# A change to a kernel

A Trainium2 kernel in Tile. Each change is traced through the code before it is run; then its result is given, and at the end why.

## The inputs

From the reference program:

~~~python
D_MODEL = 1024
BATCH = 1
SEQ = 1024
DEPTH = 2
DEC_BATCH = 8
DEC_SEQ = 4
PAST_LEN = 8192
PAGE_SIZE = 128
N_AB_LAYERS = (DEPTH + 1) // 2
N_C_LAYERS = DEPTH // 2
S5_WIDTH = D_MODEL // 2
S5_GROUP_CH = 16
S5_GROUPS = S5_WIDTH // S5_GROUP_CH
S5_STATE = 64
RET_HEADS = 4
RET_DK = (D_MODEL // 2) // RET_HEADS
RET_DV = RET_DK
RET_QK = RET_HEADS * RET_DK
RET_WIDTH = RET_HEADS * RET_DV
RET_CHUNK = 128
HG_EXPAND = 128
HG_HEADS = D_MODEL // HG_EXPAND
HG_DK = HG_EXPAND
HG_DV = D_MODEL // HG_HEADS
HG_QF = HG_HEADS * HG_DK
HG_WIDTH = HG_HEADS * HG_DV
HG_CHUNK = 16
D_FF = 2816
CONV_W = 3
AB_IN = S5_WIDTH + 2 * RET_QK + 2 * RET_WIDTH
C_IN = 2 * HG_QF + 2 * HG_WIDTH
NORM_EPS = 1e-6
ROPE_BASE = 10000.0
kernel_name = 'hybrid_s5_retention_hgrn2_convffn_step'
F32 = jnp.float32
~~~

The reference program's inputs, by name, type and shape:

~~~text
x_prompt: float32 [1, 1024, 1024]
x_sample: float32 [8, 4, 1024]
state_s5_re: float32 [1, 8, 32, 64]
state_s5_im: float32 [1, 8, 32, 64]
state_ret: float32 [1, 8, 4, 128, 128]
state_hgrn: float32 [1, 8, 8, 128, 128]
state_ffn_conv: float32 [2, 8, 2, 2816]
pos_sample: int32 [8]
norm_mix: float32 [2, 1024]
norm_ffn: float32 [2, 1024]
norm_final: float32 [1024]
w_in_ab: float32 [1, 1024, 2560]
s5_lam_re: float32 [1, 32, 64]
s5_lam_im: float32 [1, 32, 64]
s5_log_dt: float32 [1, 32]
s5_b_re: float32 [1, 32, 64, 16]
s5_b_im: float32 [1, 32, 64, 16]
s5_c_re: float32 [1, 32, 16, 64]
s5_c_im: float32 [1, 32, 16, 64]
s5_d: float32 [1, 32, 16]
s5_glu_w: float32 [1, 512, 512]
s5_glu_b: float32 [1, 512]
w_out_ab: float32 [1, 1024, 1024]
w_in_c: float32 [1, 1024, 4096]
hg_lb_logits: float32 [2, 1024]
hg_norm_w: float32 [1, 128]
w_out_c: float32 [1, 1024, 1024]
ffn_w_gate: float32 [2, 1024, 2816]
ffn_w_up: float32 [2, 1024, 2816]
ffn_conv_w: float32 [2, 3, 2816]
ffn_conv_b: float32 [2, 2816]
ffn_w_down: float32 [2, 2816, 1024]
~~~

## The kernel

This version passes the check below. Parts that the changes do not touch are left out, as marked.

~~~python
import math
from contextlib import ExitStack
import numpy as np
import concourse.bass as bass
import concourse.tile as tile
from concourse import mybir
from concourse._compat import with_exitstack
F32 = mybir.dt.float32
F32R = mybir.dt.float32r
I32 = mybir.dt.int32
U8 = mybir.dt.uint8
AF = mybir.ActivationFunctionType
OP = mybir.AluOpType
PSUM = bass.MemoryType.PSUM
DRAM = bass.MemoryType.DRAM
D = 1024
SEQ = 1024
NB, TS = 8, 4
NS = NB * TS
NT = SEQ + NS
KD = D // 128
CH = ((0, 384), (384, 768), (768, NT))
# ... lines 23 to 25 left out
_CUTS = [0] + list(range(NF % GRP or GRP, NF + 1, GRP))
GROUPS = [list(range(a, b)) for a, b in zip(_CUTS, _CUTS[1:])]
RH, HH = 4, 8
SG, SH, SP, ST = 32, 16, 64, 8
NCK = SEQ // ST
EPS = 1e-6
MAGIC = 12582912.0
# ... lines 33 to 39 stand in the diff
     "c1": 0.6, "c2": 0.5, "c3": 0.6, "c4": 0.5, "t0": 3.4}
def _layout(table, items):
    at = 0
    for name, n in items:
        table[name] = (at, at + n)
        at += n
    return at
NVEC = _layout(VEC, [("nm0", 8), ("nm1", 8), ("nf0", 8), ("nf1", 8), ("nl", 8), ("glub", 4),
# ... lines 48 to 51 left out
def _pieces(x, bits):
    out = []
    for b in bits:
        m, e = math.frexp(x)
        p = math.ldexp(math.floor(m * 2 ** b), e - b)
        out.append(p)
        x -= p
    return out + [x]
class Trunk:
    def __init__(self, ctx, tc, I, O):
        self.tc, self.nc, self.I, self.O = tc, tc.nc, I, O
        nc = self.nc
        self.const = ctx.enter_context(tc.tile_pool(name="const", bufs=1))
        self.arena = ctx.enter_context(tc.tile_pool(name="arena", bufs=24))
        self.wp = ctx.enter_context(tc.tile_pool(name="wp", bufs=2))
        self.psp = ctx.enter_context(tc.tile_pool(name="psp", bufs=4, space=PSUM))
# ... lines 68 to 73 left out
        self.now = 0.0
# ... lines 75 to 85 left out
        self.sacc = self.const.tile([128, NT], F32, name="sacc")
        self.rstd = self.const.tile([128, NT], F32, name="rstd")
    def nm(self, s):
        self.uid += 1
        return f"{s}_{self.uid}"
    def v(self, name, i=None):
        a, b = VEC[name]
        return self.vec[:, a:b] if i is None else self.vec[:, a + i:a + i + 1]
    def c(self, name, i=None):
        a, b = CST[name]
        return self.cst[:, a:b] if i is None else self.cst[:, a + i:a + i + 1]
    def row(self, s, dt=F32):
        return self.arena.tile([128, NT], dt, tag="row", name=self.nm(s))
    def acc(self):
        return self.psp.tile([128, 384], F32, tag="acc", name=self.nm("acc"), bufs=4)
    def misc(self, shape=(128, 512)):
        return self.psp.tile(list(shape), F32, tag="misc", name=self.nm("misc"), bufs=4)
    def tmp(self, s="t", dt=F32):
# ... lines 104 to 113 stand in the diff
            s = slice(c, c + 512)
            nc.sync.dma_start(raw, ap[:, s])
            def conv(raw=raw, s=s, eng=self.lo_eng):
                nc.scalar.activation(hi[:, s], raw, AF.Copy)
                eng.tensor_tensor(lo[:, s], raw, hi[:, s].bitcast(F32), OP.subtract)
            todo.append(conv)
        return (hi, lo), todo
    def at(self, dt, fn):
        self.seq += 1
        self.side.append(((self.now if self.base is None else self.base) + dt, self.seq, fn))
        self.side.sort(key=lambda x: x[:2])
    def tick(self, w=1.0):
        self.now += w
        self.run_side(self.now)
    def chain(self, t, steps):
        for dt, fn in steps:
            t += dt
            self.at(t, fn)
    def flush(self):
        self.run_side(None)
    def run_side(self, until):
        while self.side and (until is None or self.side[0][0] <= until):
            self.base, _, fn = self.side.pop(0)
            fn()
        self.base = None
    def run_jobs(self):
        jobs = self.jobs
        wj = [i for i, j in enumerate(jobs) if j[1] is not None]
        got, nxt = {}, 0
        def begin():
            nonlocal nxt
            if nxt < len(wj):
                got[wj[nxt]] = self.fetch(jobs[wj[nxt]][1], jobs[wj[nxt]][2])
# ... lines 147 to 149 left out
        def drain(todo):
            while todo:
                todo.pop(0)()
        self.begin, self.drain = begin, drain
        for i, (fn, ap, n) in enumerate(jobs):
            if ap is None:
                fn()
# ... lines 157 to 159 left out
            w, todo = got.pop(i)
            drain(todo)
            if nxt < len(wj) and not got:
                td = begin()
                for t in (0.7, 1.1):
                    self.at(t, lambda td=td: td and td.pop(0)())
            fn(w)
        self.jobs = []
    def mm1(self, ps, w, act, k, o, c0, c1, first, last):
        hi, lo = w
        ah, al = act[k]
        for p, (a, b) in enumerate(((hi, ah), (hi, al), (lo, ah))):
            self.nc.tensor.matmul(ps[:, :c1 - c0], a[:, o:o + 128], b[:, c0:c1],
                                  start=first and p == 0, stop=last and p == 2)
    def mm(self, ps, w, act, ks, off, c0, c1):
        n = len(ks)
        for i, k in enumerate(ks):
            self.mm1(ps, w, act, k, off + 128 * i, c0, c1, i == 0, i == n - 1)
            if i == n // 2 - 1:
                self.tick(n / (2 * KD))
    def dense(self, w, act, evac, ks=range(KD), off=0, chunks=range(len(CH))):
        for ci in chunks:
            c0, c1 = CH[ci]
            ps = self.acc()
# ... lines 184 to 207 stand in the diff
        self.rms3(a, b, ps)
        self.nc.vector.tensor_tensor(self.rstd[:, c0:c1], a, b, OP.mult)
    def rms1(self, ones, sq):
        nc = self.nc
        n = sq.shape[1]
        ps = self.misc()[:, :n]
        nc.tensor.matmul(ps, ones, sq, start=True, stop=True)
        nc.scalar.preload_act_table_set("natural_log_exp_and_others")
        nc.scalar.activation(sq, ps, AF.Ln, bias=self.eps)
        return sq, self.tmp("rb")[:, :n], ps
    def rms2(self, a, b, ps):
        self.nc.scalar.activation(a, a, AF.Exp, scale=-0.5)
        self.nc.scalar.activation(b, a, AF.Square)
    def rms3(self, a, b, ps):
# ... lines 222 to 232 stand in the diff
        nc = self.nc
        nc.vector.tensor_scalar(out, x, scale, MAGIC, OP.mult, OP.add)
        nc.vector.tensor_scalar(out, out, MAGIC, None, OP.subtract)
    def exp(self, out, x, n):
        nc = self.nc
        a, b, c, d = (self.tmp("ex")[:, :n] for i in range(4))
        ti = self.tmp("exi", I32)[:, :n]
        nc.vector.tensor_scalar(a, x, -87.0, 88.0, OP.max, OP.min)
        nc.vector.tensor_scalar(b, a, 1.0 / math.log(2.0), MAGIC, OP.mult, OP.add)
        nc.vector.tensor_scalar(c, b, MAGIC, None, OP.subtract)
# ... lines 243 to 252 left out
    def sincos(self, sin, cos, a, n):
        nc = self.nc
        k, kh, r, m = (self.tmp("sc")[:, :n] for i in range(4))
# ... lines 256 to 260 left out
        nc.vector.tensor_tensor(k, k, kh, OP.subtract)
        src = a
        for p in pcs:
            for q in (kh, k):
                nc.vector.scalar_tensor_tensor(r, q, -p, src, OP.mult, OP.add)
                src = r
# ... lines 267 to 277 left out
    def layer0(self):
        tc, nc, I, O = self.tc, self.nc, self.I, self.O
        es = ExitStack()
        hx, yret = {}, {}
        self.uD = [self.dram.tile([128, ST * 136], F32, name=f"uD{r}") for r in range(4)]
        self.yD = [self.dram.tile([128, ST * 136], F32, name=f"yD{r}") for r in range(4)]
        def start():
            self.lo_eng = nc.gpsimd
            self.tp = es.enter_context(tc.tile_pool(name="tpA", bufs=TPA))
            self.hp = es.enter_context(tc.tile_pool(name="hpA", bufs=2))
# ... lines 288 to 295 stand in the diff
                    nc.sync.dma_start(xt[k], I["x"][k])
            def w_in(rt):
                hi, lo = (self.wp.tile([128, 1024], F32R, tag=t, name=self.nm(t)) for t in ("whi", "wlo"))
                W.append((hi, lo))
                for c in range(0, 1024, 512):
                    raw = self.wp.tile([128, 512], F32, tag="raw", name=self.nm("raw"))
                    nc.sync.dma_start(raw, I["w_ab"][rt][:, c:c + 512])
                    yield
                    nc.vector.tensor_copy(hi[:, c:c + 512], raw)
                    nc.gpsimd.tensor_tensor(lo[:, c:c + 512], raw, hi[:, c:c + 512].bitcast(F32), OP.subtract)
                    yield
            w0, w1 = w_in(0), w_in(1)
            next(w0)
            x_in(0)
            next(w1)
# ... lines 311 to 318 stand in the diff
                    next(w1)
                    x_in(3, 4, 5, 6, 7)
                    nc.sync.dma_start(self.cst, I["cst"])
# ... lines 322 to 353 stand in the diff
            self.u_store(us, rt)
            u_work(rt)
            if rt == 3:
                t, n = P["scan0"], P["scan"]
                for c in range(0, NCK, 2):
                    self.at(t + n * c / NCK, lambda c=c: self.s5_scan(c, c + 2))
# ... lines 360 to 368 stand in the diff
                self.v_tile(w, hx, R)
                self.retention(h, R, yret, P["retL"] if h == RH - 1 else P["ret"])
            self.job(lambda w, R=R: self.rot_tile(w, hx, R, "q"), I["w_ab"][4 + h])
            self.job(lambda w, R=R: self.rot_tile(w, hx, R, "k"), I["w_ab"][8 + h])
            self.job(v_job, I["w_ab"][12 + h])
        es2 = ExitStack()
        gy, gs, ys, X, hn = {}, {}, {}, {}, {}
        def open2():
            self.flush()
# ... lines 378 to 381 left out
            for h in range(RH):
                ys[4 + h] = tuple(self.pp.tile([128, NT], F32R, tag="p", name=self.nm("ys")) for _ in range(2))
                if h < RH - 1:
                    self.at(0.3 + 0.7 * h, lambda h=h: self.split(yret[h], 0, NT, ys[4 + h]))
        def open3():
            for m in range(KD):
                X[m] = self.row("x")
                nc.sync.dma_start(X[m], I["x"][m])
            for r in range(4):
                yl = self.pp.tile([128, NT], F32, tag="p", name=self.nm("yl"))
                d = self.yD[r].rearrange("p (j c) -> p j c", c=136)
                nc.sync.dma_start(yl[:, :SEQ].rearrange("p (j c) -> p j c", j=ST), d[:, :, 8:136])
                nc.sync.dma_start(yl[:, SEQ:].rearrange("p (t b) -> p t b", t=TS), d[:, 0:TS, 0:8])
                gy[r] = self.row("gy")
                gs[r] = (self.row("gh", F32R), self.row("gl", F32R))
                self.at(0.5 + 1.0 * r, lambda r=r, yl=yl: gelu(r, yl))
        def gelu(r, yl):
            nc.scalar.activation(gy[r][:, :SEQ].rearrange("p (c j) -> p j c", j=ST),
                                 yl[:, :SEQ].rearrange("p (j c) -> p j c", j=ST), AF.Gelu_apprx_tanh)
            nc.scalar.activation(gy[r][:, SEQ:].rearrange("p (b t) -> p t b", t=TS),
                                 yl[:, SEQ:].rearrange("p (t b) -> p t b", t=TS), AF.Gelu_apprx_tanh)
            self.at(0.7, lambda: self.split(gy[r], 0, NT, gs[r]))
        for h in range(RH):
            if h == RH - 1:
                self.job(open2)
            self.job(lambda w, h=h: self.gate_tile(w, hx, yret[h], ys.get(4 + h)), I["w_ab"][16 + h])
        self.job(open3)
        def half(w, ks, mp, last):
            for i in range(2):
                m = 2 * mp + i
                def evac(ci, ps, c0, c1, m=m):
                    nc.vector.tensor_tensor(X[m][:, c0:c1], ps, X[m][:, c0:c1], OP.add)
                    if last:
                        self.prep_chunk(m, X[m][:, c0:c1], c0, c1, hn, "nf0")
                self.dense(w, ys, evac, ks=ks, off=512 * i)
        def glu(w, mp):
            for i in range(2):
                m = 2 * mp + i
                ys[m] = tuple(self.pp.tile([128, NT], F32R, tag="p", name=self.nm("ys")) for _ in range(2))
                def evac(ci, ps, c0, c1, m=m):
                    t = self.tmp("sg")
# ... lines 423 to 425 left out
                    self.split(t[:, :n], c0, c1, ys[m])
                self.dense(w, gs, evac, ks=range(4), off=512 * i)
        for mp in range(4):
            self.job(lambda w, mp=mp: half(w, range(4, 8), mp, False), I["w_oab"][4 + mp])
        for mp in range(2):
            self.job(lambda w, mp=mp: glu(w, mp), I["w_glu"][mp])
        for mp in range(4):
            self.job(lambda w, mp=mp: half(w, range(4), mp, True), I["w_oab"][mp])
        self.job(lambda: es2.close())
        return X, hn
    def out_tile(self, w, ys, m, xsrc, X, hn, wname):
        nc = self.nc
        X[m] = self.row("x")
        nc.sync.dma_start(X[m], xsrc)
        def evac(ci, ps, c0, c1):
# ... lines 441 to 452 stand in the diff
                                    ps[:, n:].rearrange("p (b t) -> p t b", t=TS),
                                    self.rstd[:, SEQ:].rearrange("p (b t) -> p t b", t=TS), OP.mult)
    def u_tile(self, w, hx, us, chunks):
        self.dense(w, hx, lambda ci, ps, c0, c1: self.u_evac(us, ps, c0, c1), chunks=chunks)
    def u_store(self, us, rt):
        nc = self.nc
        up = us[:, :SEQ].rearrange("p (j c) -> p j c", j=ST)
        d = self.uD[rt].rearrange("p (j c) -> p j c", c=136)
        sm = us[:, SEQ:].rearrange("p (t b) -> p t b", t=TS)
        for j0, o, os_ in ((0, 8, 0), (4, 0, 128)):
            nc.sync.dma_start(d[:, j0:j0 + 4, o:o + 128], up[:, j0:j0 + 4])
            nc.sync.dma_start(d[:, j0:j0 + 4, os_:os_ + NB], sm)
    def s5_setup(self):
        nc, sp = self.nc, self.s5
        n = SG
        def small(s):
            return sp.tile([128, n], F32, name=s, tag=s)
# ... lines 470 to 478 stand in the diff
        ar, ai = self.ar, self.ai
        nc.vector.memset(ar[:, :, 0], 1.0)
        nc.vector.memset(ai[:, :, 0], 0.0)
# ... lines 482 to 487 stand in the diff
            yr = ar[:, :, k:k + 1].to_broadcast([128, SG, k])
            yi = ai[:, :, k:k + 1].to_broadcast([128, SG, k])
            a, b = ta[:, :, :k], tb[:, :, :k]
            nc.vector.tensor_tensor(a, xr, yr, OP.mult)
            nc.vector.tensor_tensor(b, xi, yi, OP.mult)
            nc.vector.tensor_tensor(ar[:, :, k + 1:2 * k + 1], a, b, OP.subtract)
            nc.vector.tensor_tensor(a, xr, yi, OP.mult)
            nc.vector.tensor_tensor(b, xi, yr, OP.mult)
            nc.vector.tensor_tensor(ai[:, :, k + 1:2 * k + 1], a, b, OP.add)
# ... lines 497 to 502 stand in the diff
        nc.vector.tensor_tensor(den, lre, lre, OP.mult)
        nc.vector.tensor_tensor(t, lim, lim, OP.mult)
        nc.vector.tensor_tensor(den, den, t, OP.add)
        nc.vector.reciprocal(den, den)
        nc.vector.tensor_tensor(fr, nr, lre, OP.mult)
        nc.vector.tensor_tensor(t, ni, lim, OP.mult)
        nc.vector.tensor_tensor(fr, fr, t, OP.add)
        nc.vector.tensor_tensor(fr, fr, den, OP.mult)
        nc.vector.tensor_tensor(fi, ni, lre, OP.mult)
# ... lines 512 to 517 stand in the diff
        self.nai4 = small("s_nai4")
        lo, hi = slice(0, 64), slice(64, 128)
        nc.vector.tensor_scalar(self.nfi, fi, -1.0, None, OP.mult)
        nc.vector.tensor_copy(self.fis[lo], self.nfi[lo])
        nc.vector.tensor_copy(self.fis[hi], fi[hi])
        nc.vector.tensor_scalar(self.frs[lo], fr[lo], -1.0, None, OP.mult)
        nc.vector.tensor_copy(self.frs[hi], fr[hi])
        nc.vector.tensor_scalar(self.nai, ai[:, :, 8], -1.0, None, OP.mult)
        nc.vector.tensor_scalar(self.nai4, ai[:, :, 4], -1.0, None, OP.mult)
        self.sall = sp.tile([128, SG, 137], F32, name="sall")
# ... lines 528 to 533 stand in the diff
            tz = sp.tile([128, 2, 128], F32, name=f"tz{i}")
            nc.gpsimd.memset(bz, 0.0)
            nc.gpsimd.memset(tz, 0.0)
            self.zb.append((bz, tz))
        nc.gpsimd.tensor_copy(self.sall[:, :, 0:8], self.xs)
    def u_load(self, u):
# ... lines 540 to 543 left out
        src = self.uD[u // 2][64 * (u % 2):64 * (u % 2) + 64].rearrange("(g h) c -> h g c", h=SH)
        for j in range(ST):
            o = 0 if j < 4 else 8
            nc.sync.dma_start(t[16 * j:16 * j + 16, :, o:o + 136], src[:, :, 136 * j:136 * j + 136])
# ... lines 548 to 567 left out
    def s5_x(self, u, t, dt):
        nc = self.nc
        ld = {}
        def pair(p):
            if p == 0:
                ld["bc"] = self.bc(u)
            bc = ld["bc"]
            g = 4 * u + 2 * p
            b1 = self.s5.tile([128, 2, SH], F32, tag="b1", name=self.nm("b1"), bufs=2)
            b2 = self.s5.tile([128, 2, SH], F32, tag="b2", name=self.nm("b2"), bufs=2)
            self.bst(bc, g, 2, b1, self.fr, self.fis, False)
            self.bst(bc, g, 2, b2, self.frs, self.nfi, True)
            va, vb = self.tmp("va"), self.tmp("vb")
            va4 = va[:, :256].rearrange("p (g j h) -> p g j h", g=2, h=SH)
            vb4 = vb[:, :256].rearrange("p (g j h) -> p g j h", g=2, h=SH)
            for i in range(2):
                sh = [128, ST, SH]
                nc.gpsimd.tensor_tensor(va4[:, i], b1[:, i, None, :].to_broadcast(sh),
                                        self.ar[:, g + i, 7::-1][:, :, None].to_broadcast(sh), OP.mult)
                nc.gpsimd.tensor_tensor(vb4[:, i], b2[:, i, None, :].to_broadcast(sh),
                                        self.ai[:, g + i, 7::-1][:, :, None].to_broadcast(sh), OP.mult)
            nc.gpsimd.tensor_tensor(va[:, :256], va[:, :256], vb[:, :256], OP.add)
            self.at(P["x1"], lambda: turn(p, va))
        def turn(p, va):
            if p == 0:
                ld["ut"] = self.u_load(u)
            pt = self.misc()
            vt = self.tmp("vt")
            for i in range(2):
                nc.tensor.transpose(pt[:, 128 * i:128 * i + 128], va[:, 128 * i:128 * i + 128], self.ident)
            nc.scalar.activation(vt[:, :256], pt[:, :256], AF.Copy)
            self.at(P["x2"], lambda: prod(p, vt))
        def prod(p, vt):
            G = slice(4 * u + 2 * p, 4 * u + 2 * p + 2)
            ut = ld["ut"]
            px = self.misc()
            for i in range(2):
                nc.tensor.matmul(px[:, 136 * i:136 * i + 136], vt[:, 128 * i:128 * i + 128],
                                 ut[:, 2 * p + i, 8:144], start=True, stop=True)
            pv = px[:, :272].rearrange("p (g c) -> p g c", g=2)
            nc.scalar.activation(self.sall[:, G, 9:137], pv[:, :, 0:128], AF.Copy)
            nc.vector.tensor_copy(self.xs[:, G, :], pv[:, :, 128:136])
        for p in range(2):
            self.at(t + p * dt, lambda p=p: pair(p))
    def s5_scan(self, c0, c1):
        nc, sp = self.nc, self.s5
        lo, hi = slice(0, 64), slice(64, 128)
        A, B, N = self.ar[:, :, 8], self.ai[:, :, 8], self.nai
        if c0 == 0:
            ar, ai, na = self.ar[:, :, 4:5], self.ai[:, :, 4:5], self.nai4[:, :, None]
            s = self.sall[:, :, 0:8]
            t2 = self.tmp("s_t2")[:, :SG * NB].rearrange("p (g b) -> p g b", b=NB)
            sh = [64, SG, NB]
            nc.vector.tensor_tensor(t2[hi], s[lo], ai[lo].to_broadcast(sh), OP.mult)
            nc.vector.tensor_tensor(t2[lo], s[hi], na[hi].to_broadcast(sh), OP.mult)
# ... lines 623 to 625 left out
            nc.sync.dma_start(self.O["s5s"], self.xs)
        for c in range(c0, c1):
# ... lines 628 to 631 left out
            nc.vector.tensor_tensor(t2[hi], s[lo], B[lo], OP.mult)
            nc.vector.tensor_tensor(t2[lo], s[hi], N[hi], OP.mult)
# ... lines 634 to 636 left out
        if c1 == NCK:
            f = sp.tile([128, SG], F32, name="s_fin")
            nc.gpsimd.tensor_copy(f, self.sall[:, :, 136])
            nc.sync.dma_start(self.O["s5p"], f)
    def s5_y(self, u, t, dt):
        nc, sp = self.nc, self.s5
        ld = {}
        def pair(p):
# ... lines 645 to 653 left out
            ca, cb = self.tmp("ca"), self.tmp("cb")
# ... lines 655 to 667 left out
            self.at(P["y1"], lambda: toep(p, bz3, t3, ca3))
        def toep(p, bz3, t3, ca3):
            if p == 0:
                ld["ut"] = self.u_load(u)
            pt = self.misc()
# ... lines 673 to 677 left out
            for q in range(4):
                s = slice(32 * q, 32 * q + 32)
                nc.scalar.activation(t3[s, :, 32 * q:128], p3[s, :, 0:128 - 32 * q], AF.Copy)
            self.at(P["y2"], lambda: prod(p, ca3, t3))
# ... lines 682 to 790 left out
    def retention(self, h, R, yret, span):
# ... lines 792 to 802 left out
        def first(n):
            c = slice(128 * n, 128 * n + 128)
            ps = self.misc()
            nc.tensor.matmul(ps[:, 0:128], k[:, c], q[:, c], start=True, stop=True)
            nc.tensor.transpose(ps[:, 128:256], k[:, c], self.ident)
            sT = self.hp.tile([128, 128], F32, tag="sT", name=self.nm("sT"), bufs=3)
            kt = self.hp.tile([128, 128], F32, tag="kt", name=self.nm("kt"), bufs=3)
            nc.vector.tensor_tensor(sT, ps[:, 0:128], dec, OP.mult)
            nc.scalar.activation(kt, ps[:, 128:256], AF.Copy, scale=self.c("kdec", h))
            qd = None
            if n:
                qd = self.hp.tile([128, 128], F32, tag="qd", name=self.nm("qd"), bufs=3)
                nc.gpsimd.tensor_tensor(qd, q[:, c], qdec, OP.mult)
            st[n] = sT, kt, qd
        def second(n):
# ... lines 818 to 829 left out
            nc.scalar.activation(o[:, 128 * n:128 * n + 128], po[:, 0:128], AF.Copy)
            R["S"] = S2
            if n == SEQ // 128 - 1:
                nc.sync.dma_start(self.O["ret"][h][:, 0], S2)
        def sample0():
            st["ld"] = self.sample_load(self.I["st_ret"][h])
        def sample1():
            ps = self.misc()
# ... lines 838 to 846 left out
        def sample2():
            sT, qd, ks = st["s"]
            st["po"] = self.misc()
# ... lines 850 to 852 left out
        def sample3(hf):
            sT, qd, ks = st["s"]
            self.sample_kv(st["ld"][hf], hf, ks, float(gam ** TS), self.O["ret"][h][:, 1:9], qd, st["po"])
            if hf:
                nc.scalar.activation(o[:, sc], st["po"][:, 0:NS], AF.Copy)
        u = span / 10.0
        lag = P["lagA"]
        for n in range(SEQ // 128):
            self.at(1.4 + u * n, lambda n=n: first(n))
            self.at(1.4 + u * n + lag, lambda n=n: second(n))
        t = 1.4 + 4.5 * u
        self.chain(t, [(0.0, sample0), (0.0, sample1), (lag, sample2), (P["kv"], lambda: sample3(1))])
        self.at(max(1.4 + 7 * u + lag, t + lag + P["kv"]) + 0.1, lambda: self.head_norm(o, None))
    def head_norm(self, o, wcol):
        nc = self.nc
        def squares():
            st["f"] = []
            for c0, c1 in CH:
                sq = self.tmp("nsq")[:, :c1 - c0]
                nc.scalar.activation(sq, o[:, c0:c1], AF.Square)
                st["f"].append(sq)
        def means():
            st["r"] = [self.rms1(self.ones_h, sq) for sq in st["f"]]
# ... lines 876 to 882 left out
        def scale():
            for (c0, c1), (a, b, ps) in zip(CH, st["r"]):
                oc = o[:, c0:c1]
                if wcol is None:
# ... lines 887 to 890 left out
        self.chain(0.0, [(0.0, squares), (P["n1"], means), (P["n2"], est), (P["n3"], newton), (P["n4"], scale)])
    def gate_tile(self, w, hx, y, pair=None):
        nc = self.nc
        def evac(ci, ps, c0, c1):
            n = c1 - c0
            t = self.tmp("gt")
            nc.vector.tensor_tensor(t[:, :n], ps, self.rstd[:, c0:c1], OP.mult)
            nc.scalar.activation(t[:, :n], t[:, :n], AF.Silu)
            nc.gpsimd.tensor_tensor(y[:, c0:c1], y[:, c0:c1], t[:, :n], OP.mult)
            if pair is not None:
                self.split(y[:, c0:c1], c0, c1, pair)
        self.dense(w, hx, evac)
    def ffn(self, l, X, hx, wname, X_dst):
        tc, nc, I, O = self.tc, self.nc, self.I, self.O
        es = ExitStack()
        hn = {}
        H = {}
# ... lines 908 to 913 left out
        self.job(start)
# ... lines 915 to 917 left out
        def gate(w, m):
            prev = [None]
            def evac(ci, ps, c0, c1):
                n = c1 - c0
                last = c1 > SEQ
                npr = min(c1, SEQ) - c0
# ... lines 924 to 928 left out
                nc.vector.tensor_tensor(ext[:, 2:2 + npr], ps[:, :npr], self.rstd[:, c0:c0 + npr], OP.mult)
                ln = npr
                if last:
                    e = ext[:, 2 + npr:2 + npr + 6 * NB].rearrange("p (b s) -> p b s", s=6)
                    nc.gpsimd.tensor_copy(e[:, :, 0:2], self.stc[:, m])
                    nc.vector.tensor_tensor(e[:, :, 2:6], ps[:, npr:].rearrange("p (b t) -> p b t", t=TS),
                                            self.rstd[:, SEQ:].rearrange("p (b t) -> p b t", t=TS), OP.mult)
# ... lines 936 to 939 left out
                cv = self.tmp("cv")
                nc.scalar.activation(cv[:, :ln], ext[:, 0:ln], AF.Identity, bias=self.v(f"cb{l}", m),
                                     scale=cwv(0, m))
# ... lines 943 to 947 left out
                s = self.tmp("sl")
                nc.gpsimd.tensor_tensor(s[:, :npr], cv[:, :npr], self.rstd[:, c0:c0 + npr], OP.mult)
                if last:
                    nc.gpsimd.tensor_tensor(
                        s[:, npr:n].rearrange("p (b t) -> p b t", t=TS),
                        cv[:, 2 + npr:2 + npr + 6 * NB].rearrange("p (b s) -> p b s", s=6)[:, :, 0:4],
                        self.rstd[:, SEQ:].rearrange("p (b t) -> p b t", t=TS), OP.mult)
                sil[m, ci] = s
            self.dense(w, hx, evac)
        def up(w, m):
            hh = self.fp.tile([128, NT], F32R, tag="hid", name=self.nm("hdh"))
            hl = self.fp.tile([128, NT], F32R, tag="hid", name=self.nm("hdl"))
            H[m] = (hh, hl)
            def evac(ci, ps, c0, c1):
# ... lines 962 to 964 left out
                self.split(s[:, :n], c0, c1, H[m])
            self.dense(w, hx, evac)
        def down(w, gi, mp):
            grp = GROUPS[gi]
            per = 8 // len(grp)
            fin = gi == len(GROUPS) - 1
            for i in range(per):
                m = per * mp + i
                def evac(ci, ps, c0, c1, m=m):
                    nc.vector.tensor_tensor(X[m][:, c0:c1], ps, X[m][:, c0:c1], OP.add)
                    if fin:
                        self.prep_chunk(m, X[m][:, c0:c1], c0, c1, hn, wname)
                        if X_dst is not None and c1 == NT:
                            nc.sync.dma_start(X_dst[m], X[m])
                self.dense(w, H, evac, ks=grp, off=128 * len(grp) * i)
        def emit_down(gi):
# ... lines 981 to 1003 stand in the diff
    def layer1(self, hx, xD):
        tc, nc, I, O = self.tc, self.nc, self.I, self.O
        es = ExitStack()
        Y = {}
        def start():
            self.lo_eng = nc.gpsimd
# ... lines 1010 to 1014 left out
            for t, n, src in ((self.mdiag, 128, I["mdiag"]), (self.msamp, NS, I["msamp"])):
                mt = self.tmp("mask")
                nc.sync.dma_start(mt[0:n, :n], src)
# ... lines 1018 to 1024 left out
            for i in range(2):
                t = hp.tile([128, 384], F32, tag=f"d1{i}", name=f"d1{i}", bufs=1)
                nc.gpsimd.memset(t, 0.0)
                self.d1.append(t)
            self.f0 = []
            for i in range(2):
                t = hp.tile([128, 388], F32, tag=f"f0{i}", name=f"f0{i}", bufs=1)
                nc.gpsimd.memset(t, 0.0)
                self.f0.append(t)
# ... lines 1034 to 1039 left out
            for i in range(3):
                t = hp.tile([128, 128], F32, tag=f"sTb{i}", name=f"sTb{i}", bufs=1)
                nc.gpsimd.memset(t, 0.0)
                self.sTb.append(t)
# ... lines 1044 to 1048 left out
        self.job(start)
        def qtile(w, R):
            q = self.hp.tile([128, NT], F32, tag="kr", name=self.nm("hq"))
            R["q"] = q
            def evac(ci, ps, c0, c1):
                nc.vector.tensor_tensor(q[:, c0:c1], ps, self.rstd[:, c0:c1], OP.mult)
            self.dense(w, hx, evac)
        def ftile(w, R, h):
            R["z"] = {}
            def evac(ci, ps, c0, c1):
                z = self.tmp("hz")
                R["z"][ci] = z
                nc.vector.tensor_tensor(z[:, :c1 - c0], ps, self.rstd[:, c0:c1], OP.mult)
                nc.scalar.activation(z[:, :c1 - c0], z[:, :c1 - c0], AF.Sigmoid)
            self.dense(w, hx, evac)
            Y[h] = self.row("hy")
            self.hgrn(h, R, Y[h], P["hgL"] if h == HH - 1 else 9.0 if h < LAG else 12.0)
        es2 = ExitStack()
        X, hn, ys = {}, {}, {}
        def open2():
            self.flush()
# ... lines 1070 to 1073 left out
            for h in range(HH):
                ys[h] = tuple(self.pp.tile([128, NT], F32R, tag="p", name=self.nm("ys")) for _ in range(2))
                if h < HH - 1:
                    self.at(0.2 + 0.4 * h, lambda h=h: self.split(Y[h], 0, NT, ys[h]))
        def gjob(h):
            self.job(lambda w, h=h: self.gate_tile(w, hx, Y[h], ys.get(h)), I["w_c"][24 + h])
        for h in range(HH):
            R = {}
            self.job(lambda w, R=R: qtile(w, R), I["w_c"][h])
            self.job(lambda w, R=R, h=h: ftile(w, R, h), I["w_c"][8 + h])
            self.job(lambda w, R=R: self.v_tile(w, hx, R), I["w_c"][16 + h])
            if h >= LAG:
                gjob(h - LAG)
        for h in range(HH - LAG, HH):
            if h == HH - 1:
                self.job(open2)
            gjob(h)
        for m in range(KD):
            self.job(lambda w, m=m: self.out_tile(w, ys, m, xD[m], X, hn, "nf1"),
                     I["w_oc"][m])
        self.job(lambda: es2.close())
        return X, hn
    def hg_lb(self):
# ... lines 1097 to 1101 left out
        nc.vector.tensor_tensor(e0, a, m, OP.subtract)
        nc.vector.tensor_tensor(e1, b, m, OP.subtract)
# ... lines 1104 to 1112 left out
        nc.vector.tensor_tensor(self.lb, s, e0, OP.subtract)
# ... lines 1114 to 1116 left out
    def hgrn(self, h, R, o, span):
# ... lines 1118 to 1125 left out
        def prep(ci):
            c0, c1 = CH[ci]
            n = c1 - c0
            last = c1 > SEQ
            np_ = min(c1, SEQ) - c0
# ... lines 1131 to 1133 left out
            for a, b, s in segs:
                f0v, dv, zv = (t[:, a:b].rearrange("p (b s) -> p b s", s=s) for t in (f0, d1, z))
                nc.scalar.activation(f0v[:, :, 1:s], zv[:, :, 1:s], AF.Identity, scale=oml, bias=lb)
                V.tensor_scalar(dv[:, :, 0:1], zv[:, :, 0:1], oml, lb, OP.mult, OP.add)
            C[ci] = {"k": z}
            self.chain(0.0, [(P["c1"], lambda: scans(ci, n, last)), (P["c2"], lambda: base(ci, n, np_, c0, c1)),
                             (P["c3"], lambda: levels(ci, n, np_, c0, c1)), (P["c4"], lambda: kfin(ci, n))])
        def scans(ci, n, last):
# ... lines 1142 to 1144 left out
            nc.scalar.activation(d["k"][:, :n], d["k"][:, :n], AF.Identity, scale=nom, bias=oml)
            F, S = d["F"], d["S"] = self.tmp("hF"), self.tmp("hS")
            V.tensor_tensor_scan(F[:, :n], f0[:, :n], d1[:, :n], 0.0, OP.mult, OP.add)
            V.tensor_tensor_scan(S[:, n - 1::-1], f0[:, n:0:-1], end[:, n - 1::-1], 0.0, OP.mult, OP.add)
        def base(ci, n, np_, c0, c1):
            d = C[ci]
            k, F, S, q = d["k"], d["F"], d["S"], R["q"][:, c0:c1]
            Rc, qm, km = self.tmp("hR"), self.tmp("qm"), self.tmp("km")
# ... lines 1153 to 1194 left out
        def first(nn):
            ci, i = divmod(nn, 3)
            qm, km, lv, qf, kf, F = parts(ci)
            c = slice(128 * i, 128 * i + 128)
            p1 = self.misc()
            nc.tensor.matmul(p1[:, 0:128], km[:, c], qm[:, c], start=True, stop=True)
            q32, k32 = lv[32]
            q64, k64 = lv[64]
            for b in range(2):
                cc = slice(64 * i + 32 * b, 64 * i + 32 * b + 32)
                nc.tensor.matmul(p1[64 * b:64 * b + 32, 128:160], k32[:, cc], q32[:, cc], start=True, stop=True)
            cc = slice(64 * i, 64 * i + 64)
            nc.tensor.matmul(p1[0:64, 192:256], k64[:, cc], q64[:, cc], start=True, stop=True)
            nc.tensor.transpose(p1[:, 256:384], kf[:, c], self.ident)
            sT = self.sTb[self.nst % 3]
            self.nst += 1
            V.copy_predicated(sT, self.mdiag, p1[:, 0:128])
            for b in range(2):
                nc.scalar.activation(sT[64 * b:64 * b + 32, 64 * b + 32:64 * b + 64],
                                     p1[64 * b:64 * b + 32, 128:160], AF.Copy)
            nc.scalar.activation(sT[0:64, 64:128], p1[0:64, 192:256], AF.Copy)
            kt = hp.tile([128, 128], F32, tag="kt", name=self.nm("kt"))
            nc.scalar.activation(kt, p1[:, 256:384], AF.Copy)
            st[nn] = sT, kt
# ... lines 1219 to 1263 left out
        for ci in range(3):
# ... lines 1265 to 1271 left out
    def build(self):
        xD = [self.dram.tile([128, NT], F32, name=f"xD{m}") for m in range(KD)]
        X, h = self.layer0()
        h = self.ffn(0, X, h, "nm1", xD)
        X, h = self.layer1(h, xD)
# ... lines 1277 to 1344 left out
    cr, ci = (a[n][0].transpose(2, 0, 1) for n in ("s5_c_re", "s5_c_im"))
# ... lines 1346 to 1353 left out
    A["w_ab"] = _wtiles(a["w_in_ab"][0])
# ... lines 1355 to 1364 left out
        for grp in GROUPS:
# ... lines 1366 to 1385 left out
def kernel(**inputs):
# ... lines 1387 to 1389 left out
    arrays, I, O = {}, {}, {}
    for name, a in _arrays({k: np.asarray(v) for k, v in inputs.items()}).items():
        arrays[f"in_{name}_dram"] = a
        I[name] = nc.dram_tensor(f"in_{name}_dram", a.shape, mybir.dt.from_np(a.dtype), kind="ExternalInput").ap()
    for name, shape in _OUTS.items():
        O[name] = nc.dram_tensor(f"out_{name}_dram", shape, F32, kind="ExternalOutput").ap()
# ... lines 1396 to 1399 left out
        for grp in GROUPS:
# ... lines 1401 to 1407 left out
~~~

## The check

Each version is built for the chip and then run in the instruction-level simulator with its race detector on. The run must end, and the outputs must be finite and agree with the reference within bounds. A version can fail by a data race, a semaphore race, a deadlock, NaN or inf, wrong values, a read of memory that it has not written, or a refusal by the build. The simulator fills memory that was never written with NaN and refuses most reads of bytes that still belong to an earlier tile. Tile gives a tile its slot at its first write; tiles of one tag take their slots in the order in which the code first writes them, while other ready work may be reordered; a deadlock over slots is found when the kernel is built.

## Change 1, to the kernel above

~~~diff
--- before.py
+++ after.py
@@ -33,7 +33,7 @@
 VEC = {}
 CST = {}
 TPA, TPC, LAG = 11, 24, 5
-P = {"stats": 1.0, "n1": 1.3, "n2": 0.6, "n3": 0.5, "n4": 0.6,
+P = {"stats": 1.5, "prep": 0.3, "n1": 1.3, "n2": 0.6, "n3": 0.5, "n4": 0.6,
      "vt": 1.2, "lagA": 1.4, "lagC": 1.4, "kv": 1.3,
      "x1": 1.6, "x2": 1.4, "y1": 1.5, "y2": 1.5,
      "x0": 1.2, "x": 1.0, "scan0": 6.0, "scan": 20.0, "y": 1.7, "ret": 9.0, "retL": 5.0, "hgL": 8.0,
@@ -104,10 +104,13 @@
         return self.tp.tile([128, 384], dt, tag="tmp", name=self.nm(s))
     def job(self, fn, ap=None, n=1024):
         self.jobs.append((fn, ap, n))
-    def fetch(self, ap, n):
-        nc = self.nc
-        hi = self.wp.tile([128, 1024], F32R, tag="whi", name=self.nm("whi"))
-        lo = self.wp.tile([128, 1024], F32R, tag="wlo", name=self.nm("wlo"))
+    def fetch(self, ap, n, rows=False):
+        nc = self.nc
+        if rows:
+            hi, lo = self.row("whr", F32R), self.row("wlr", F32R)
+        else:
+            hi = self.wp.tile([128, 1024], F32R, tag="whi", name=self.nm("whi"))
+            lo = self.wp.tile([128, 1024], F32R, tag="wlo", name=self.nm("wlo"))
         todo = []
         for c in range(0, n, 512):
             raw = self.wp.tile([128, 512], F32, tag="raw", name=self.nm("raw"))
@@ -184,24 +187,34 @@
             self.mm(ps, w, act, ks, off, c0, c1)
             evac(ci, ps[:, :c1 - c0], c0, c1)
             self.tick(len(ks) / (2 * KD))
-    def split(self, src, c0, c1, pair, scale=None):
+    def split(self, src, c0, c1, pair, scale=None, defer=0.0):
         nc = self.nc
         hi, lo = pair
+        h, l = hi[:, c0:c1], lo[:, c0:c1]
         if scale is None:
-            nc.scalar.activation(hi[:, c0:c1], src, AF.Copy)
-            nc.vector.tensor_tensor(lo[:, c0:c1], src, hi[:, c0:c1].bitcast(F32), OP.subtract)
+            nc.scalar.activation(h, src, AF.Copy)
         else:
-            nc.scalar.activation(hi[:, c0:c1], src, AF.Copy, scale=scale)
-            nc.vector.scalar_tensor_tensor(lo[:, c0:c1], src, scale, hi[:, c0:c1].bitcast(F32),
-                                           OP.mult, OP.subtract)
-    def stat(self, k, src, c0, c1, eng=None):
+            nc.scalar.activation(h, src, AF.Copy, scale=scale)
+        def rest():
+            if scale is None:
+                nc.vector.tensor_tensor(l, src, h.bitcast(F32), OP.subtract)
+            else:
+                nc.vector.scalar_tensor_tensor(l, src, scale, h.bitcast(F32), OP.mult, OP.subtract)
+        self.later(defer, rest)
+    def later(self, dt, fn):
+        if dt:
+            self.at(dt, fn)
+        else:
+            fn()
+    def stat(self, k, src, c0, c1, eng, defer):
         nc = self.nc
         if k == 0:
             nc.scalar.activation(self.sacc[:, c0:c1], src, AF.Square)
         else:
             sq = self.tmp("sq")
             nc.scalar.activation(sq[:, :c1 - c0], src, AF.Square)
-            (eng or nc.gpsimd).tensor_tensor(self.sacc[:, c0:c1], self.sacc[:, c0:c1], sq[:, :c1 - c0], OP.add)
+            self.later(defer, lambda: eng.tensor_tensor(self.sacc[:, c0:c1], self.sacc[:, c0:c1],
+                                                        sq[:, :c1 - c0], OP.add))
     def stats_done(self, c0, c1):
         a, b, ps = self.rms1(self.ones_d, self.sacc[:, c0:c1])
         self.rms2(a, b, ps)
@@ -222,11 +235,12 @@
         self.nc.vector.scalar_tensor_tensor(b, ps, EPS, b, OP.add, OP.mult)
         self.nc.vector.tensor_scalar(b, b, -0.5, 1.5, OP.mult, OP.add)
     def prep_chunk(self, k, src, c0, c1, hx, wname, eng=None):
-        self.stat(k, src, c0, c1, eng)
+        defer = 0.0 if eng else P["prep"]
         if wname is not None:
             if k not in hx:
                 hx[k] = (self.row("hh", F32R), self.row("hl", F32R))
-            self.split(src, c0, c1, hx[k], self.v(wname, k))
+            self.split(src, c0, c1, hx[k], self.v(wname, k), defer)
+        self.stat(k, src, c0, c1, eng or self.nc.gpsimd, defer)
         if k == KD - 1 and eng is None:
             self.at(P["stats"], lambda: self.stats_done(c0, c1))
     def rnd(self, out, x, scale):
@@ -288,8 +302,8 @@
             self.s5 = es.enter_context(tc.tile_pool(name="s5p", bufs=1))
             self.cst = self.hp.tile([128, NCST], F32, name="cst", tag="cst", bufs=1)
             self.sample_setup()
-        def first(_):
-            W, todo, xt = [], [], {}
+        def first():
+            W, xt = [], {}
             def x_in(*ks):
                 for k in ks:
                     xt[k] = self.row("x0")
@@ -311,8 +325,9 @@
             x_in(1, 2)
             next(w0)
             next(w1)
-            units = [(0, 0), (0, 1), (0, 2), (1, 0), (1, 1)]
-            ps = [self.acc() for i in range(4)] + [self.misc()]
+            units = [(t, ci) for t in range(2) for ci in range(3)]
+            ps = [self.acc() for i in range(4)] + [self.misc() for i in range(2)]
+            setup = self.s5_setup()
             for k in range(KD):
                 if k == 1:
                     next(w0)
@@ -322,32 +337,39 @@
                 if k == 3:
                     for w in (w0, w1):
                         next(w)
+                    w2, todo = self.fetch(I["w_ab"][2], 1024, rows=True)
+                if k == 6:
+                    self.drain(todo)
                 for ci, (c0, c1) in enumerate(CH):
                     self.prep_chunk(k, xt[k][:, c0:c1], c0, c1, hx, "nm0", nc.vector if ci == 2 else nc.gpsimd)
                 for (t, ci), p in zip(units, ps):
                     self.mm1(p, W[t], hx, k, 128 * k, *CH[ci], k == 0, k == KD - 1)
-            self.tick(2.0)
-            us = [self.row("us") for i in range(2)]
+                next(setup, None)
+            self.tick(5.0)
+            us = [self.row("us") for i in range(3)]
+            for (t, ci), p in zip(units[:2], ps):
+                self.u_raw(us[t], p, *CH[ci])
             for ci, (c0, c1) in enumerate(CH):
                 self.stats_done(c0, c1)
-            for (t, ci), p in zip(units, ps):
+            for i, ((t, ci), p) in enumerate(zip(units, ps)):
                 c0, c1 = CH[ci]
-                self.u_evac(us[t], p[:, :c1 - c0], c0, c1)
-            self.u_store(us[0], 0)
+                self.u_evac(us[t], None if i < 2 else p[:, :c1 - c0], c0, c1)
+            for t in range(2):
+                self.u_store(us[t], t)
             todo = self.begin()
-            for t in (0.4, 0.8):
+            for t in (0.7, 1.1):
                 self.at(t, lambda: todo and todo.pop(0)())
-            self.s5_setup()
-            self.u_tile(W[1], hx, us[1], range(2, 3))
-            self.u_store(us[1], 1)
-            self.drain(todo)
+            for _ in setup:
+                pass
             self.at(0.1, self.rot_tables)
             u_work(0)
             u_work(1)
+            self.u_tile(w2, hx, us[2], range(3))
+            self.u_store(us[2], 2)
+            u_work(2)
         def u_work(rt):
             for i in range(2):
-                self.s5_x(2 * rt + i, P["x0"] + P["x"] * i + (P["x"] * 2 * rt if rt < 2 else (P["x"] * 2 - 3.0) * rt + 3.0),
-                          0.5 * P["x"])
+                self.s5_x(2 * rt + i, P["x0"] + P["x"] * (2 * rt + i) - 3.0 * max(rt - 1, 0), 0.5 * P["x"])
         def u_job(w, rt):
             us = self.row("us")
             self.u_tile(w, hx, us, range(len(CH)))
@@ -360,9 +382,8 @@
                 for u in range(8):
                     self.s5_y(u, t + n - 0.5 + P["y"] * u, 0.5 * P["y"])
         self.job(start)
-        self.job(lambda: first(None))
-        for rt in range(2, 4):
-            self.job(lambda w, rt=rt: u_job(w, rt), I["w_ab"][rt])
+        self.job(first)
+        self.job(lambda w: u_job(w, 3), I["w_ab"][3])
         for h in range(RH):
             R = {}
             def v_job(w, h=h, R=R):
@@ -441,12 +462,14 @@
             nc.vector.tensor_tensor(X[m][:, c0:c1], ps, X[m][:, c0:c1], OP.add)
             self.prep_chunk(m, X[m][:, c0:c1], c0, c1, hn, wname)
         self.dense(w, ys, evac)
+    def u_raw(self, us, ps, c0, c1):
+        self.nc.vector.tensor_copy(us[:, :SEQ].rearrange("p (j c) -> p j c", j=ST)[:, :, c0 // ST:c1 // ST],
+                                   ps[:, :c1 - c0].rearrange("p (c j) -> p j c", j=ST))
     def u_evac(self, us, ps, c0, c1):
         nc = self.nc
-        up = us[:, :SEQ].rearrange("p (j c) -> p j c", j=ST)
         n = min(c1, SEQ) - c0
-        nc.vector.tensor_tensor(up[:, :, c0 // ST:(c0 + n) // ST],
-                                ps[:, :n].rearrange("p (c j) -> p j c", j=ST),
+        up = us[:, :SEQ].rearrange("p (j c) -> p j c", j=ST)[:, :, c0 // ST:(c0 + n) // ST]
+        nc.vector.tensor_tensor(up, up if ps is None else ps[:, :n].rearrange("p (c j) -> p j c", j=ST),
                                 self.rstd[:, c0:c0 + n].rearrange("p (c j) -> p j c", j=ST), OP.mult)
         if c1 > SEQ:
             nc.vector.tensor_tensor(us[:, SEQ:].rearrange("p (t b) -> p t b", t=TS),
@@ -470,9 +493,11 @@
         dt, mag, ang, sn, cs = (small(s) for s in ("s_dt", "s_mag", "s_ang", "s_sn", "s_cs"))
         lre, lim = self.v("lre"), self.v("lim")
         self.exp(dt, self.v("ldt"), n)
+        yield
         nc.vector.tensor_tensor(ang, lim, dt, OP.mult)
         nc.vector.tensor_tensor(dt, lre, dt, OP.mult)
         self.exp(mag, dt, n)
+        yield
         self.sincos(sn, cs, ang, n)
         self.ar = sp.tile([128, SG, 9], F32, name="ar")
         self.ai = sp.tile([128, SG, 9], F32, name="ai")
@@ -482,6 +507,7 @@
         nc.vector.tensor_tensor(ar[:, :, 1], mag, cs, OP.mult)
         nc.vector.tensor_tensor(ai[:, :, 1], mag, sn, OP.mult)
         ta, tb = (self.tmp("pw")[:, :4 * SG].rearrange("p (g t) -> p g t", t=4) for i in range(2))
+        yield
         k = 1
         while k < 8:
             xr, xi = ar[:, :, 1:k + 1], ai[:, :, 1:k + 1]
@@ -497,6 +523,7 @@
             k *= 2
         fr = small("s_fr")
         fi = small("s_fi")
+        yield
         den, nr, t = mag, sn, cs
         ni = ai[:, :, 1]
         nc.vector.tensor_scalar(nr, ar[:, :, 1], 1.0, None, OP.subtract)
@@ -512,6 +539,7 @@
         nc.vector.tensor_tensor(t, nr, lim, OP.mult)
         nc.vector.tensor_tensor(fi, fi, t, OP.subtract)
         nc.vector.tensor_tensor(fi, fi, den, OP.mult)
+        yield
         self.fr = fr
         self.fis, self.frs, self.nfi = small("s_fis"), small("s_frs"), small("s_nfi")
         self.nai = small("s_nai")
@@ -528,6 +556,7 @@
         self.xs = sp.tile([128, SG, NB], F32, name="s_xs")
         nc.gpsimd.memset(self.sall[:, :, 8:9], 0.0)
         nc.sync.dma_start(self.xs, self.I["st_s5"])
+        yield
         self.zb = []
         for i in range(2):
             bz = sp.tile([128, 2, 144], F32, name=f"bz{i}")
@@ -981,23 +1010,51 @@
             for mp in range(KD * len(GROUPS[gi]) // 8):
                 self.job(lambda w, gi=gi, mp=mp: down(w, gi, mp),
                          I["w_dn"][l][gi][mp])
+        def down_out(w):
+            grp, aps = GROUPS[-1], I["w_dn"][l][-1]
+            per = 8 // len(grp)
+            W = [w]
+            def more():
+                if len(W) < len(aps):
+                    w, todo = self.fetch(aps[len(W)], 1024, rows=True)
+                    W.append(w)
+                    self.at(0.35 if len(W) == 2 else 0.8, lambda: (self.drain(todo), more()))
+            more()
+            T = {}
+            for ci, (c0, c1) in enumerate(CH):
+                n = c1 - c0
+                for m in range(KD):
+                    if m == per * len(W):
+                        self.run_side(self.now + 0.8)
+                    ps = self.acc()
+                    self.mm(ps, W[m // per], H, grp, 128 * len(grp) * (m % per), c0, c1)
+                    x = X[m][:, c0:c1]
+                    nc.vector.tensor_tensor(x, ps[:, :n], x, OP.add)
+                    self.prep_chunk(m, x, c0, c1, hn, None)
+                    if m not in T:
+                        T[m] = self.row("fy")
+                    nc.scalar.activation(T[m][:, c0:c1], x, AF.Copy, scale=self.v("nl", m))
+                    self.tick(len(grp) / (2 * KD))
+                def out(m, c0=c0, c1=c1):
+                    eng = nc.gpsimd if c1 == NT and m % 3 == 2 else nc.vector
+                    t = T[m][:, c0:c1]
+                    eng.tensor_tensor(t, t, self.rstd[:, c0:c1], OP.mult)
+                    nc.sync.dma_start(O["y"][m][:, c0:c1], t)
+                for m in range(KD):
+                    self.at(P["stats"] + 0.6 + 0.1 * m, lambda m=m, out=out: out(m))
         for gi, grp in enumerate(GROUPS):
             for i, m in enumerate(grp):
                 self.job(lambda w, m=m: gate(w, m), I["w_gate"][l][m])
                 self.job(lambda w, m=m: up(w, m), I["w_up"][l][m])
                 if i == 0 and gi:
                     emit_down(gi - 1)
-        emit_down(len(GROUPS) - 1)
+        if wname is None:
+            self.job(down_out, I["w_dn"][l][-1][0])
+        else:
+            emit_down(len(GROUPS) - 1)
         def end():
+            self.flush()
             nc.sync.dma_start(O["conv"][l], self.cvo.rearrange("p m c -> p (m c)"))
-            if wname is None:
-                self.flush()
-                for ci, (c0, c1) in enumerate(CH):
-                    for m in range(KD):
-                        t = self.tmp("fy")
-                        nc.vector.scalar_tensor_tensor(t[:, :c1 - c0], X[m][:, c0:c1], self.v("nl", m),
-                                                       self.rstd[:, c0:c1], OP.mult, OP.mult)
-                        nc.sync.dma_start(O["y"][m][:, c0:c1], t[:, :c1 - c0])
             es.close()
         self.job(end)
         return hn
~~~

### Trace

1. Hunks in order.
- `P`: "stats" 1.0 to 1.5, new "prep" 0.3.
- `fetch(rows=True)`: hi/lo come from arena tag "row" (24 slots); raws stay on "raw" (2 slots).
- `split`, `stat`, `prep_chunk`: the lo subtraction and the `sacc` add can be deferred; split now precedes stat.
- `first`: six units on 4 "acc" and 2 "misc" banks; `w2` fetched into rows; `s5_setup` interleaved; `u_raw`; three `us` rows; u tile 2 moves in.
- `u_work`: timing formula. Job list: only rt 3 remains a `u_job`.
- `u_raw`, `u_evac` with `ps=None`: PSUM copy, then in-place multiply.
- `s5_setup` becomes a generator with six yields; tags "tmp" and s5 tiles.
- `down_out`: chunk-outer last down group, rows "whr", "wlr", "fy"; `end` flushes first.

2. Deferral in `prep_chunk`. In `first`, `eng` is always passed, so `defer = 0.0` and lo is traced before `mm1` reads it. Elsewhere lo and the add are traced at now+0.3. Are they traced before their readers? `sacc`: k=0 writes at once; add k lands at its evac time +0.3; `stats_done` comes at +1.5 from k=7, after add 7. Adds for one chunk come from evacs in rising k, and a stale deferred add before the next k=0 would need a new phase within 0.3. `src` is `X[m][:, c0:c1]` after its final add, so it is unchanged when the deferred read runs.

3. Reader of deferred lo. The last evac (m=7, chunk 2) of `half(last=True)` has ks of 4: `self.tick(len(ks) / (2 * KD))` = 0.25 < 0.3, so `hn[7]` lo for 768:1056 is still pending when the job ends. The next matmul job is `gate` m=0: chunk 0 `mm` reads k=0..3, ticks 0.5, then k=4..7 for columns 0:384. The chunk 0 lo of m=7 was traced earlier. Chunk 2 is read after more than 2 ticks. That order holds.

4. Reader of `rstd` with stats at 1.5. Let T be the time of the m=7 chunk 2 evac, with quarter ticks. Chunk 0 evac is at T−1.0, chunk 1 at T−0.5. `stats_done` is due at T+0.5, T+1.0, T+1.5. The job ends at T+0.25. In `gate`, the chunk 0 mid-`mm` tick reaches T+0.75 ≥ T+0.5, so stats precede the evac. Chunk 1 evac follows T+1.75, chunk 2 follows T+2.75. For `out_tile` (8 ks): chunk 0 at T−2, due T−0.5; fine. For `down`, a group length g gives steps of g/8 per chunk: chunk 0 is due at T−g/4+1.5, the next evac at T+g/16+0.5; this needs 5g/16 ≥ 1, so g ≥ 3.2. GRP is left out. `per = 8 // len(grp)` and `KD * len // 8` suggest g=4 or a divisor of 8; with D_FF/128 = 22 and g=4 the cuts are 0,2,6,…,22 and the last group has 4, giving 1.25 ≥ 1. The new `self.flush()` in `end` removes the question altogether for `ffn`, as it traces all pending work before layer 1.

5. Pool closing after layer 0. `self.job(lambda: es2.close())` follows the last `half` with pending side work: a deferred add holding an `sq` tmp from `self.tp`, and `stats_done` calling `self.tmp("rb")` from whichever pool is then current. The add reads an `sq` whose pool may close 0.25 after the evac, before the 0.3 deferral. Which pool es2 holds and whether `ffn.start` flushes is left out (lines 378–381, 908–913). For layer 1's `out_tile`, the tick is 0.5 ≥ 0.3 and the add is traced before the close. For layer 0 the point stays open on unprinted lines; the printed lines do not show a fault.

6. PSUM in `first`. Tags: 4 acc plus 4 misc = 8 banks. Units hold acc×4 and misc×2. `stats_done` ×3 takes one misc each through `rms1`; two slots are free, and each is released after its own `rms3`, which depends on no evac. `s5_setup` shows no PSUM use. The misc units are (1,1) with n=384 and (1,2) with n=288, both within 512; `mm1` slices `ps[:, :c1-c0]`. Each unit has its own bank, so each `start` clears only its own group.

7. `u_raw`. `units[:2]` = (0,0),(0,1): columns 0:384 give c 0:48, 384:768 give 48:96, all below SEQ, so `u_evac` with `ps=None` never reaches the `c1 > SEQ` branch that slices `ps`. The view written by `u_raw` equals `up` in `u_evac`. VectorE reads fp32 PSUM and writes SBUF: legal. The in-place multiply has two SBUF inputs starting at partition 0. us[0] chunk 2 and us[1] chunks 0–2 are evacuated with i=2..5, so both rows are complete before `u_store`.

8. Row count in `first`. xt 8, hx up to 16, w2 2 written at k=6, us 3. xt[k] is free after its prep. At k=6 drain: xt 6,7 (2) + hx 0..5 (12) + 2 = 16. At the end: 16 + 2 + 3 and one for the `ct` row of `rot_tables` = 22 ≤ 24. The early x loads: 8 xt + hx 0,1 is far under. Releases depend only on earlier-traced work.

9. "raw" slots. At k=3 `next(w)` for w0 and w1 traces the last conversions: the next count per generator is 4 (start, pre-loop, k=1, k=3 per the visible calls), leaving each at its final yield. Then w2's two raws are loaded into slots freed by those conversions, and drained at k=6 by `lo_eng` = gpsimd. `begin()` comes after that drain, so no third raw waits on an untraced reader. `self.drain` is set at the head of `run_jobs`. The Trainium skill's page "GPSIMD Engine Reference" bars PSUM for that engine; these operands are SBUF.

10. `s5_setup` interleave. Eight `next` calls cover six yields plus the tail, so it ends at k=6. `ta`, `tb` are allocated before a yield and first written after; the tmp tag (11 slots) takes them at first write. Per k after k=0, three `sq` tmps are consumed at once. Inputs come from `self.v`, and `I["st_s5"]` by DMA. `u_work` runs after the generator is exhausted. `u_work(2)` follows `u_store(us[2], 2)`, so `uD[2]` is written before `u_load(4)`. With rt=3 the last turn/prod falls at 1.2+7−6+0.5+1.6+1.4 = 5.7 < scan0 6.0; rt=2 starts 3 ticks or more earlier.

11. `down_out` with g=4: per=2, four weight tiles. W[1] is fetched at once and drained at +0.35, inside m=0's end tick (0.5), before m=2 reads it. `more` then fetches W[2], due at base 0.35+0.8 = 1.15, met by now=1.25, before m=4 at 2.0; W[3] is due 1.95, met at 2.0, before m=6. Each pair of raws is converted before the next pair loads. Offset `128*4*(m%2)` matches `down`.

12. Rows there: X 8, T 8, W 6 = 22, if hx (16) is released. The last `up` precedes `down_out`, so hx has no later reader; H lives in `fp`. 22 ≤ 24.

13. `sacc` reuse across chunks: columns differ per chunk. `rms1` overwrites `sacc` chunk only after add 7. `out` is due at +0.25+2.1 onward, after stats at +1.5; T·rstd equals the old x·nl·rstd. The final chunk is traced by `flush` in `end`. All 8×3 slices of `O["y"]` are written.

14. Weighing. No printed line leads to a failure. The riskiest new access is the read of W[2] and W[3] in `down_out`, closed by the 0.8 drains and `self.run_side(self.now + 0.8)`; next is the deferred add around `es2.close()`, which rests on unprinted lines. The forecast is a pass.

Verdict before the run: it passes the check (chance of passing: 69 in 100).

### Result

The version passed the check.

## Why change 1 passed

A near version deadlocked:

~~~text
DeadlockException: Deadlock detected!
Tile rb_4049_27289 (needed by I-27291, InstActivation from kernel.py::233) is waiting for a slot of tag 'tmp' of pool 'tpF1' (bufs=10); all of that tag's slots are held by fy_4012_27083, fy_4019_27111, fy_4026_27140, fy_4029_27159, fy_4032_27182, fy_4035_27201, fy_4038_27220, fy_4041_27239, fy_4043_27257, fy_4046_27275.
Tile acc_4061_27379 (needed by I-27380, InstMatmult from kernel.py::175) is waiting for a slot of tag 'acc' of pool 'psp' (bufs=4); all of that tag's slots are held by acc_4047_27277, acc_4052_27306, acc_4055_27325, acc_4058_27354.
[cut]
~~~

From that version to this one:

~~~diff
--- before.py
+++ after.py
@@ -1021,7 +1021,7 @@
                     self.at(0.35 if len(W) == 2 else 0.8, lambda: (self.drain(todo), more()))
             more()
+            T = {}
             for ci, (c0, c1) in enumerate(CH):
                 n = c1 - c0
-                T = {}
                 for m in range(KD):
                     if m == per * len(W):
@@ -1032,11 +1032,13 @@
                     nc.vector.tensor_tensor(x, ps[:, :n], x, OP.add)
                     self.prep_chunk(m, x, c0, c1, hn, None)
-                    T[m] = self.tmp("fy")
-                    nc.scalar.activation(T[m][:, :n], x, AF.Copy, scale=self.v("nl", m))
+                    if m not in T:
+                        T[m] = self.row("fy")
+                    nc.scalar.activation(T[m][:, c0:c1], x, AF.Copy, scale=self.v("nl", m))
                     self.tick(len(grp) / (2 * KD))
-                def out(m, T=T, c0=c0, c1=c1, n=n):
+                def out(m, c0=c0, c1=c1):
                     eng = nc.gpsimd if c1 == NT and m % 3 == 2 else nc.vector
-                    eng.tensor_tensor(T[m][:, :n], T[m][:, :n], self.rstd[:, c0:c1], OP.mult)
-                    nc.sync.dma_start(O["y"][m][:, c0:c1], T[m][:, :n])
+                    t = T[m][:, c0:c1]
+                    eng.tensor_tensor(t, t, self.rstd[:, c0:c1], OP.mult)
+                    nc.sync.dma_start(O["y"][m][:, c0:c1], t)
                 for m in range(KD):
                     self.at(P["stats"] + 0.6 + 0.1 * m, lambda m=m, out=out: out(m))
~~~

The tightest place is `down_out`. Each `T[m]` is written in the evacuation of tile m and freed only by `out(m)`, which reads `self.rstd`. `rstd` comes from `stats_done`, whose `rms1` needs one more slot: `self.tmp("rb")`. The rule is from the code and the message: a slot returns only after its tile's last access, so tiles waiting for `rstd` must not fill the tag that `rstd` needs.

In the near version `T[m] = self.tmp("fy")` drew from that tag. `stats_done` is due 1.5 ticks after the m=7 evacuation. With four-tile groups (GRP is not printed) and 0.5 per m, m=0 and m=1 of the next chunk are traced first: 8 + 2 = 10 "fy" tiles, the ten holders that the message lists for 'tmp' of 'tpF1' (bufs=10). So `rb_4049_27289` gets no slot, `rstd` is never finished, and no `out(m)` frees a tile. The wait of `acc_4061_27379` is likely a consequence. The build found this, so no program existed.

`if m not in T: T[m] = self.row("fy")` closes it: eight tiles for all three chunks, in the 24-slot arena, beside X (8) and fetched weights (6), 22 in all. "tmp" stays free for `rb`. The run on a chip: not run.

The trace in hindsight. Step 12 decided it: X 8 + T 8 + W 6 = 22 ≤ 24. It did not name the `rb` cycle that the "row" tag avoids.

Step 4, "due T−0.5" for `out_tile` chunk 2 minus two chunks, holds. Step 10, "rt=2 starts 3 ticks or more earlier", holds only for the call `u_work(2)`, which the u job's 3.0 ticks put ahead of `u_work(3)`; with the offsets of `u_work` (2.2 against 1.2) the work of rt=2 starts 2 ticks earlier, and its last `prod` falls at 6.7 − 3.0 = 3.7, still before scan0 at 6.0. Step 13, "due at +0.25+2.1", holds. Step 14 is false in one part: it credits `self.run_side(self.now + 0.8)` with closing the reads of W[2] and W[3], but with groups of four `len(W)` is 2 at m=0, 3 from m=1 and 4 from m=3, so `m == per * len(W)` never holds and the call never runs; the timed drains of step 11 close those reads.

Steps 4, 11 and 12 rested on a guessed group length of 4; step 5 on left-out lines. The pass settles step 5's doubt about the deferred add near `es2.close()` and the group-length condition, for the simulator only.

To carry over. When a change holds tiles until a late value such as `rstd` arrives, check whether the code that produces that value needs a slot of the same tag, and count the holders traced before it against `bufs`.
